# First expert batch peeled out of the batch loop on the tensor, scalar and vector engines, with zero-valued waits dropped

A Trainium2 kernel in raw Bass, reviewed for correctness before it was run.

## The reference

~~~python
import math
import jax, jax.numpy as jnp
from jax import lax
import numpy as np
D_MODEL = 1024
BATCH = 1
SEQ = 128
DEPTH = 1
DEC_BATCH = 1
DEC_SEQ = 256
PAST_LEN = 128
GRID_W = 64
D_S5 = 3 * D_MODEL // 4
S5_GROUP = 16
S5_GROUPS = D_S5 // S5_GROUP
S5_STATE = 64
N_DIR = 2
DT_MIN = 1e-3
DT_MAX = 1e-1
D_FNET = D_MODEL - D_S5
FNET_GROUPS = 4
FNET_GROUP = D_FNET // FNET_GROUPS
N_BRANCH = 2
D_IN = D_S5 + D_FNET + N_BRANCH * D_MODEL
N_EXPERTS = 64
TOP_K = 6
N_EXPERT_GROUPS = 8
TOPK_GROUPS = 4
D_EXPERT = D_MODEL // 4
D_SHARED = D_MODEL // 4
ROUTED_SCALE = 2.5
N_MOD = 6
EPS = 1e-6
kernel_name = "s5_fnet_moe_prefix_diffusion_step"
def rms_norm(x, g):
    xf = x.astype(jnp.float32)
    y = xf * lax.rsqrt(jnp.mean(xf * xf, axis=-1, keepdims=True) + EPS) * g.astype(jnp.float32)
    return y.astype(x.dtype)
def grid_pos_embed(n_tokens, dtype):
    rows = n_tokens // GRID_W
    r, col = jnp.meshgrid(jnp.arange(rows, dtype=jnp.float32),
                          jnp.arange(GRID_W, dtype=jnp.float32), indexing="ij")
    quarter = D_MODEL // 4
    omega = 1.0 / (10000.0 ** (jnp.arange(quarter, dtype=jnp.float32) / quarter))
    def emb(pos):
        a = pos.reshape(-1)[:, None] * omega
        return jnp.concatenate([jnp.sin(a), jnp.cos(a)], axis=-1)
    return jnp.concatenate([emb(r), emb(col)], axis=-1).astype(dtype)
def adaln(cond, w_ada, b_ada):
    m = jax.nn.silu(cond) @ w_ada + b_ada
    m = m.reshape(cond.shape[:-1] + (N_MOD, D_MODEL))
    return [jnp.expand_dims(m[..., i, :], -2) for i in range(N_MOD)]
def _cmul(ar, ai, br, bi):
    return ar * br - ai * bi, ar * bi + ai * br
def _ssm_combine(e1, e2):
    a1r, a1i, b1r, b1i = e1
    a2r, a2i, b2r, b2i = e2
    ar, ai = _cmul(a1r, a1i, a2r, a2i)
    tr, ti = _cmul(a2r, a2i, b1r, b1i)
    return ar, ai, tr + b2r, ti + b2i
def s5_discretize(lam_re, lam_im, log_dt, b_re, b_im):
    lr = jnp.minimum(lam_re.astype(jnp.float32), -1e-4)
    li = lam_im.astype(jnp.float32)
    dt = jnp.exp(log_dt.astype(jnp.float32))[..., None]
    mag = jnp.exp(lr * dt)
    ar = mag * jnp.cos(li * dt)
    ai = mag * jnp.sin(li * dt)
    den = lr * lr + li * li
    nr = ar - 1.0
    qr = (nr * lr + ai * li) / den
    qi = (ai * lr - nr * li) / den
    br = b_re.astype(jnp.float32)
    bi = b_im.astype(jnp.float32)
    bbr = qr[..., None] * br - qi[..., None] * bi
    bbi = qr[..., None] * bi + qi[..., None] * br
    return ar, ai, bbr, bbi
def s5_scan(abar_r, abar_i, bu_r, bu_i, reverse):
    L = bu_r.shape[1]
    a_r = jnp.broadcast_to(abar_r, (1, L) + abar_r.shape)
    a_i = jnp.broadcast_to(abar_i, (1, L) + abar_i.shape)
    return lax.associative_scan(_ssm_combine, (a_r, a_i, bu_r, bu_i), reverse=reverse, axis=1)
def s5_branch(u, h0_r, h0_i, lam_re, lam_im, log_dt, b_re, b_im, c_re, c_im, d_skip, w_glu):
    Bn, L, _ = u.shape
    uf = u.astype(jnp.float32)
    ug = uf.reshape(Bn, L, S5_GROUPS, S5_GROUP)
    ar, ai, bbr, bbi = s5_discretize(lam_re, lam_im, log_dt, b_re, b_im)
    y = d_skip.astype(jnp.float32) * uf
    fin_r, fin_i = [], []
    for d in range(N_DIR):
        bu_r = jnp.einsum("gph,blgh->blgp", bbr[d], ug)
        bu_i = jnp.einsum("gph,blgh->blgp", bbi[d], ug)
        acr, aci, h_r, h_i = s5_scan(ar[d], ai[d], bu_r, bu_i, reverse=(d == 1))
        if h0_r is None:
            last = -1 if d == 0 else 0
            fin_r.append(h_r[:, last])
            fin_i.append(h_i[:, last])
        else:
            tr, ti = _cmul(acr, aci, h0_r[:, d, None].astype(jnp.float32), h0_i[:, d, None].astype(jnp.float32))
            h_r = h_r + tr
            h_i = h_i + ti
        read = (jnp.einsum("ghp,blgp->blgh", c_re[d].astype(jnp.float32), h_r)
                - jnp.einsum("ghp,blgp->blgh", c_im[d].astype(jnp.float32), h_i))
        y = y + read.reshape(Bn, L, D_S5)
    g = jax.nn.gelu(y)
    out = (g * jax.nn.sigmoid(g @ w_glu.astype(jnp.float32))).astype(u.dtype)
    if h0_r is None:
        return out, jnp.stack(fin_r, axis=1), jnp.stack(fin_i, axis=1)
    return out, None, None
def fourier_branch(z):
    Bn, L, _ = z.shape
    zf = z.astype(jnp.float32).reshape(Bn, L, FNET_GROUPS, FNET_GROUP)
    f = jnp.real(jnp.fft.fft2(zf, axes=(1, 3), norm="ortho"))
    return f.reshape(Bn, L, D_FNET).astype(z.dtype)
def moe(h, w_router, router_bias, w1, w3, w2, ws1, ws3, ws2):
    x = h.reshape(-1, D_MODEL)
    T = x.shape[0]
    scores = jax.nn.sigmoid((x @ w_router).astype(jnp.float32))
    biased = scores + router_bias.astype(jnp.float32)
    grp = biased.reshape(T, N_EXPERT_GROUPS, N_EXPERTS // N_EXPERT_GROUPS)
    grp_score = jnp.sum(lax.top_k(grp, 2)[0], axis=-1)
    _, grp_idx = lax.top_k(grp_score, TOPK_GROUPS)
    grp_mask = jnp.sum(jax.nn.one_hot(grp_idx, N_EXPERT_GROUPS, dtype=jnp.float32), axis=1)
    exp_mask = jnp.repeat(grp_mask, N_EXPERTS // N_EXPERT_GROUPS, axis=1)
    masked = jnp.where(exp_mask > 0, biased, -jnp.inf)
    _, idx = lax.top_k(masked, TOP_K)
    w = jnp.take_along_axis(scores, idx, axis=-1)
    w = w / jnp.sum(w, axis=-1, keepdims=True) * ROUTED_SCALE
    gates = jnp.sum(jax.nn.one_hot(idx, N_EXPERTS, dtype=jnp.float32) * w[..., None], axis=1)
    a = jnp.einsum("td,edf->tef", x, w1)
    b = jnp.einsum("td,edf->tef", x, w3)
    act = jax.nn.silu(a) * b * gates[:, :, None].astype(x.dtype)
    routed = jnp.einsum("tef,efd->td", act, w2)
    shared = (jax.nn.silu(x @ ws1) * (x @ ws3)) @ ws2
    return (routed + shared).reshape(h.shape).astype(h.dtype)
def trunk_layer(x, cond, h0_r, h0_i, p):
    sh1, sc1, g1, sh2, sc2, g2 = adaln(cond, p["w_ada"], p["b_ada"])
    h = rms_norm(x, p["norm1_g"]) * (1.0 + sc1) + sh1
    proj = h @ p["w_in"]
    u_s5 = proj[..., :D_S5]
    u_f = proj[..., D_S5:D_S5 + D_FNET]
    gl = jax.nn.sigmoid(proj[..., D_S5 + D_FNET:].astype(jnp.float32))
    gl = gl.reshape(gl.shape[:-1] + (N_BRANCH, D_MODEL))
    y_s5, st_r, st_i = s5_branch(u_s5, h0_r, h0_i, p["lam_re"], p["lam_im"], p["log_dt"],
                                 p["b_re"], p["b_im"], p["c_re"], p["c_im"], p["d_skip"], p["w_glu"])
    y_f = fourier_branch(u_f)
    merged = gl[..., 0, :] * (y_s5 @ p["w_proj_s5"]) + gl[..., 1, :] * (y_f @ p["w_proj_f"])
    x = x + g1 * (merged.astype(x.dtype) @ p["w_out"])
    h = rms_norm(x, p["norm2_g"]) * (1.0 + sc2) + sh2
    x = x + g2 * moe(h, p["w_router"], p["router_bias"], p["w1"], p["w3"], p["w2"],
                     p["ws1"], p["ws3"], p["ws2"])
    return x, st_r, st_i
def setup_inputs(seed: int = 0) -> dict:
    key = jax.random.key(seed)
    ks = jax.random.split(key, 32)
    f32 = jnp.float32
    nrm = lambda k, s, sc: jax.random.normal(k, s, f32) * sc
    n_idx = jnp.arange(S5_STATE, dtype=f32)
    lam_shape = (DEPTH, N_DIR, S5_GROUPS, S5_STATE)
    return {
        "x_prompt": nrm(ks[0], (BATCH, SEQ, D_MODEL), 1.0),
        "x_sample": nrm(ks[1], (DEC_BATCH, DEC_SEQ, D_MODEL), 1.0),
        "state_s5_re": nrm(ks[2], (DEC_BATCH, DEPTH, N_DIR, S5_GROUPS, S5_STATE), 0.5),
        "state_s5_im": nrm(ks[3], (DEC_BATCH, DEPTH, N_DIR, S5_GROUPS, S5_STATE), 0.5),
        "c": nrm(ks[4], (DEC_BATCH, D_MODEL), 1.0),
        "c_ctx": nrm(ks[5], (D_MODEL,), 1.0),
        "w_ada": nrm(ks[6], (DEPTH, D_MODEL, N_MOD * D_MODEL), 0.5 * D_MODEL ** -0.5),
        "b_ada": nrm(ks[7], (DEPTH, N_MOD * D_MODEL), 0.02),
        "norm1_g": 1.0 + nrm(ks[8], (DEPTH, D_MODEL), 0.02),
        "norm2_g": 1.0 + nrm(ks[9], (DEPTH, D_MODEL), 0.02),
        "w_in": nrm(ks[10], (DEPTH, D_MODEL, D_IN), D_MODEL ** -0.5),
        "lam_re": -0.5 + nrm(ks[11], lam_shape, 0.01),
        "lam_im": math.pi * n_idx + nrm(ks[12], lam_shape, 0.01),
        "log_dt": jax.random.uniform(ks[13], (DEPTH, N_DIR, S5_GROUPS), f32,
                                     math.log(DT_MIN), math.log(DT_MAX)),
        "b_re": nrm(ks[14], (DEPTH, N_DIR, S5_GROUPS, S5_STATE, S5_GROUP), (2 * S5_GROUP) ** -0.5),
        "b_im": nrm(ks[15], (DEPTH, N_DIR, S5_GROUPS, S5_STATE, S5_GROUP), (2 * S5_GROUP) ** -0.5),
        "c_re": nrm(ks[16], (DEPTH, N_DIR, S5_GROUPS, S5_GROUP, S5_STATE), S5_STATE ** -0.5),
        "c_im": nrm(ks[17], (DEPTH, N_DIR, S5_GROUPS, S5_GROUP, S5_STATE), S5_STATE ** -0.5),
        "d_skip": nrm(ks[18], (DEPTH, D_S5), 1.0),
        "w_glu": nrm(ks[19], (DEPTH, D_S5, D_S5), D_S5 ** -0.5),
        "w_proj_s5": nrm(ks[20], (DEPTH, D_S5, D_MODEL), D_S5 ** -0.5),
        "w_proj_f": nrm(ks[21], (DEPTH, D_FNET, D_MODEL), D_FNET ** -0.5),
        "w_out": nrm(ks[22], (DEPTH, D_MODEL, D_MODEL), D_MODEL ** -0.5),
        "w_router": nrm(ks[23], (DEPTH, D_MODEL, N_EXPERTS), D_MODEL ** -0.5),
        "router_bias": nrm(ks[24], (DEPTH, N_EXPERTS), 0.01),
        "w1": nrm(ks[25], (DEPTH, N_EXPERTS, D_MODEL, D_EXPERT), D_MODEL ** -0.5),
        "w3": nrm(ks[26], (DEPTH, N_EXPERTS, D_MODEL, D_EXPERT), D_MODEL ** -0.5),
        "w2": nrm(ks[27], (DEPTH, N_EXPERTS, D_EXPERT, D_MODEL), D_EXPERT ** -0.5),
        "ws1": nrm(ks[28], (DEPTH, D_MODEL, D_SHARED), D_MODEL ** -0.5),
        "ws3": nrm(ks[29], (DEPTH, D_MODEL, D_SHARED), D_MODEL ** -0.5),
        "ws2": nrm(ks[30], (DEPTH, D_SHARED, D_MODEL), D_SHARED ** -0.5),
        "final_norm_g": 1.0 + nrm(ks[31], (D_MODEL,), 0.02),
    }
def reference(x_prompt, x_sample, state_s5_re, state_s5_im, c, c_ctx, w_ada, b_ada, norm1_g, norm2_g,
              w_in, lam_re, lam_im, log_dt, b_re, b_im, c_re, c_im, d_skip, w_glu, w_proj_s5, w_proj_f,
              w_out, w_router, router_bias, w1, w3, w2, ws1, ws3, ws2, final_norm_g):
    ctx = x_prompt
    lat = x_sample + grid_pos_embed(x_sample.shape[1], x_sample.dtype)[None]
    new_re, new_im = [], []
    for l in range(DEPTH):
        p = dict(w_ada=w_ada[l], b_ada=b_ada[l], norm1_g=norm1_g[l], norm2_g=norm2_g[l], w_in=w_in[l],
                 lam_re=lam_re[l], lam_im=lam_im[l], log_dt=log_dt[l], b_re=b_re[l], b_im=b_im[l],
                 c_re=c_re[l], c_im=c_im[l], d_skip=d_skip[l], w_glu=w_glu[l], w_proj_s5=w_proj_s5[l],
                 w_proj_f=w_proj_f[l], w_out=w_out[l], w_router=w_router[l], router_bias=router_bias[l],
                 w1=w1[l], w3=w3[l], w2=w2[l], ws1=ws1[l], ws3=ws3[l], ws2=ws2[l])
        ctx, st_r, st_i = trunk_layer(ctx, c_ctx, None, None, p)
        lat, _, _ = trunk_layer(lat, c, state_s5_re[:, l], state_s5_im[:, l], p)
        new_re.append(st_r)
        new_im.append(st_i)
    y_prompt = rms_norm(ctx, final_norm_g)
    y_sample = rms_norm(lat, final_norm_g)
    new_state_re = jnp.stack(new_re, axis=1).astype(x_prompt.dtype)
    new_state_im = jnp.stack(new_im, axis=1).astype(x_prompt.dtype)
    return (y_prompt, y_sample, new_state_re, new_state_im)
_drawn_inputs = setup_inputs
def setup_inputs(seed=0):
    import zlib
    import numpy as np
    out = dict(_drawn_inputs(seed))
    spreads = {}
    factors = {'norm1_g': 3.414, 'lam_re': 4.499, 'final_norm_g': 2.885}
    for name, (base, spread) in spreads.items():
        noise = np.random.default_rng([zlib.crc32(name.encode()), seed]).standard_normal(out[name].shape)
        drawn = base * np.exp(spread * noise) if base else spread * noise
        out[name] = __import__('jax').numpy.asarray(drawn.astype(out[name].dtype))
    for name, factor in factors.items():
        out[name] = (out[name] * factor).astype(out[name].dtype)
    return out
~~~

## The kernel before

This version passed the check below.

Parts that the change does not touch are left out, as marked.

~~~python
from contextlib import ExitStack
import numpy as np
import concourse.bass as bass
from concourse import mybir
F32 = mybir.dt.float32
I32 = mybir.dt.int32
ALU = mybir.AluOpType
ACT = mybir.ActivationFunctionType
AX_X = mybir.AxisListType.X
P = 128
D = 1024
CTX, LAT = 128, 256
TOK = CTX + LAT
NT = TOK // P
GRID_W = 64
KC = D // P
DS = 768
FT = DS // P
DF = 256
G, GH, NS = 48, 16, 64
Q = G // 2
DQ = 2 * Q
LC = 8
NC = TOK // LC
CC = CTX // LC
KW = (2 * LC - 1) * GH
E, TOPK, EG, EGS, EGK = 64, 6, 8, 8, 4
FE = 256
SL = 64
BATCH = 8
RING = 4
EPS = 1e-6
SCALE = 2.5
MAGIC = 1.5 * 2.0 ** 23
PI_A, PI_B, PI_C = 6.28125, 0.0019350051879882812, 3.0199157663701e-07
BIG = 1e30
C_ID, C_TRI, C_ONE, C_IOTA, C_M16, C_PAR, C_LOW = 0, 128, 256, 384, 448, 464, 496
N_CONST = 560
F_CTX, F_LAT, F_BC, F_BS = 0, 256, 1280, 1408
N_DFT = 1536
OUTS = dict(y_prompt=(1, CTX, D), y_sample=(1, LAT, D), st_re=(1, 1, 2, G, NS), st_im=(1, 1, 2, G, NS))
def shape_constants():
    p = np.arange(P)
    k = np.zeros((P, N_CONST), np.float32)
    k[:, C_ID:C_ID + P] = np.eye(P)
    k[:, C_TRI:C_TRI + P] = p[:, None] < p[None, :]
    k[:, C_ONE:C_ONE + P] = 1.0
    k[:, C_IOTA:C_IOTA + 64] = np.arange(64)
    k[:, C_M16:C_M16 + GH] = (p[:, None] % GH) == np.arange(GH)
    k[:, C_PAR:C_PAR + 32] = (p[:, None] // NS) == (np.arange(32) // GH)
    k[:, C_LOW:C_LOW + 64] = (np.arange(8)[:, None] > np.arange(8)[None, :]).reshape(-1)
    f = np.zeros((P, N_DFT))
    def dft(n):
# ... lines 54 to 64 left out
    def emb(pos):
        a = pos.astype(np.float32)[:, None] * omega
        return np.concatenate([np.sin(a), np.cos(a)], -1)
    t = np.arange(LAT)
    pos = np.concatenate([emb(t // GRID_W), emb(t % GRID_W)], -1).astype(np.float32)
    return k, f.astype(np.float32), pos
def build(nc, i, o):
    with ExitStack() as ctx:
        def sem(name):
            return ctx.enter_context(nc.semaphore(name))
        sb = ctx.enter_context(nc.sbuf_tensor("sb", [P, 53184], F32))
        bank = [ctx.enter_context(nc.psum_tensor(f"bank{n}", [P, 512], F32)) for n in range(8)]
# ... lines 77 to 91 left out
        ada_dram = nc.dram_tensor("ada_dram", [2, 6 * D], F32).ap()
# ... lines 93 to 96 left out
        BP = at(o_A, 12288).rearrange("p (r n s h) -> p r n s h", r=2, n=DQ, h=GH)
        CP = at(o_B, 12288).rearrange("p (r n s h) -> p r n s h", r=2, n=DQ, h=GH)
        KK = at(o_K, FT * KW).rearrange("p (f k) -> p f k", f=FT)
        hT = at(o_H, KC * TOK).rearrange("p (c t) -> p c t", c=KC)
        uT = at(o_U, FT * TOK).rearrange("p (f t) -> p f t", f=FT)
        Z = at(o_Z, 768).rearrange("p (j n) -> p j n", j=NT)
        NR = 5
# ... lines 104 to 132 left out
        LD, DT = rows[:, 21, 0:2], rows[:, 21, 4:6]
        CL = at(o_A + 3072, 12 * P).rearrange("p (f n) -> p f n", n=P)
        BL = at(o_V, 1536).rearrange("p (r n h) -> p r n h", r=2, h=GH)
        CT = at(o_V + 1536, 1536).rearrange("p (r n h) -> p r n h", r=2, h=GH)
# ... lines 137 to 143 left out
        def src_cond(name):
            v = i[name]
            v = v.rearrange("(a d) -> a d", a=1) if len(v.shape) == 1 else v
            return v.rearrange("a (p c) -> p (a c)", p=P)
        with nc.Block() as block:
            @block.sync
            def _(sp):
# ... lines 151 to 176 left out
            def _(pool):
# ... lines 178 to 192 left out
                for m in (0, 1, 2, 4):
                    av = a_pow[{0: 0, 1: 0, 2: 1, 4: 2}[m]]
                    w = max(m, 1)
                    for d in range(2):
                        for half in range(2):
# ... lines 198 to 204 left out
                            else:
                                src = [CP[:, r, qs, 8 - w:8, :] for r in range(2)]
                                dst = slice(8 - 2 * w, 8 - w)
                            flat = lambda v: v.rearrange("p n s h -> p n (s h)")
                            src = [flat(v) for v in src]
                            outs = [flat(CP[:, r, qs, dst, :]) for r in range(2)]
# ... lines 211 to 383 left out
            def _(dve):
# ... lines 385 to 394 left out
                dve.wait_ge(s_rows, 80)
                step(ts(LR, LR, -1e-4, None, ALU.min))
                dve.wait_ge(prm_act, 1)
                for a in range(2):
                    cols = slice(a * NS, (a + 1) * NS)
                    ts(TH[:, cols], LI[:, cols], DT[:, a:a + 1], None, ALU.mult)
                    ins = ts(XR[:, cols], LR[:, cols], DT[:, a:a + 1], None, ALU.mult)
                ins.then_inc(prm_dve, 1)
                dve.wait_ge(prm_dve, 1)
                step(ts(KQ, TH, 1.0 / (2 * np.pi), MAGIC, ALU.mult, ALU.add))
                step(ts(KQ, KQ, MAGIC, None, ALU.subtract))
                step(stt(out=RR, in0=KQ, scalar=-PI_A, in1=TH, op0=ALU.mult, op1=ALU.add))
                step(stt(out=RR, in0=KQ, scalar=-PI_B, in1=RR, op0=ALU.mult, op1=ALU.add))
                step(stt(out=RR, in0=KQ, scalar=-PI_C, in1=RR, op0=ALU.mult, op1=ALU.add))
                step(ts(RR, RR, 3.1415925, -3.1415925, ALU.min, ALU.max))
                ts(RH, RR, 0.5, None, ALU.mult).then_inc(prm_dve, 1)
                tt(DEN, LR, LR, ALU.mult)
                step(tt(T1, LI, LI, ALU.mult))
# ... lines 413 to 418 left out
                step(tt(AR, MG, CS, ALU.mult))
                step(ts(NRr, AR, 1.0, None, ALU.subtract))
                tt(T1, AI, LI, ALU.mult)
                step(tt(T2, NRr, LR, ALU.mult))
# ... lines 423 to 446 left out
                def norm(j):
# ... lines 448 to 452 left out
                    else:
                        ts(nst[:, 23:24], x[:, 0:1], 1.0, None, ALU.mult).then_inc(nrm_xt, 1)
                    dve.wait_ge(nrm_sq, j + 1)
                    ts(nst[:, 4 + j:5 + j], nst[:, j:j + 1], 1.0 / D, EPS, ALU.mult, ALU.add).then_inc(nrm_ms, 1)
                    dve.wait_ge(nrm_rt, j + 1)
                    step(nc.vector.reciprocal(nst[:, 12 + j:13 + j], nst[:, 8 + j:9 + j]))
                    ts(x, x, nst[:, 12 + j:13 + j], None, ALU.mult).then_inc(nrm_xn, 1)
                norm(0)
                norm(1)
# ... lines 462 to 467 left out
                dve.wait_ge(s_b, 32)
                flat = lambda v: v.rearrange("p n s h -> p n (s h)")
                def bp_level(d, m):
                    w = max(m, 1)
# ... lines 472 to 504 left out
        U = at(o_U, G * NC).rearrange("p (g k) -> p g k", g=G)
        V = at(o_V, 2 * DQ * NC).rearrange("p (r n k) -> p r n k", r=2, n=DQ)
        GLT = at(o_A, 16 * TOK).rearrange("p (m t) -> p m t", m=16)
        Sin = at(o_A + 6144, 2 * DQ * NC).rearrange("p (r n k) -> p r n k", r=2, n=DQ)
        Srev = at(o_S, 768).rearrange("p (b r n k) -> p b r n k", b=2, r=2, n=4)
        BT = at(o_T, 2048).rearrange("p (s x n) -> p s x n", s=4, x=4)
# ... lines 511 to 524 left out
        NUC = LC * FT // 4
        def uc_copy(b):
            f, half = divmod(b, 2)
            dst = Uc[:, D * f:D * f + D].rearrange("p (g s h) -> p s g h", g=8, h=GH)[:, 4 * half:4 * half + 4]
            return dst, bank[b % 2][0:NC, :].rearrange("p (s g h) -> p s g h", s=4, h=GH)
        with nc.Block() as block:
            @block.sync
            def _(sp):
# ... lines 533 to 675 left out
            def _(dve):
# ... lines 677 to 701 left out
                for j in range(32):
                    for ctx_seq in (True, False):
                        if ctx_seq and j >= CC or not ctx_seq and j == 31:
                            continue
                        s, x, sm = state[ctx_seq], (t1 if ctx_seq else t2), (scan_c if ctx_seq else scan_l)
# ... lines 707 to 717 left out
                        tt(s, s, x, ALU.add).then_inc(fin_ok if last else sm, 1)
                        if not last:
                            dve.wait_ge(sm, n + 4)
                            sv = s.rearrange("p r (d q) -> p r d q", d=2)
                            tf, tb = cols(S4, ctx_seq, j + 1)
                            nc.vector.tensor_copy(tf, sv[:, :, 0])
                            ins = nc.vector.tensor_copy(tb, sv[:, :, 1])
                            if not ctx_seq and j == 30:
                                ins.then_inc(scan_ok, 2)
                        if ctx_seq:
# ... lines 728 to 742 left out
        AT = at(o_H, FT * TOK).rearrange("p (f t) -> p f t", f=FT)
        yfT = at(o_H + FT * TOK, 2 * TOK).rearrange("p (f t) -> p f t", f=2)
        PQ = at(o_V, 4 * TOK).rearrange("p (f x t) -> p f x t", f=2, x=2)
# ... lines 746 to 750 left out
        X = at(o_W, NT * D).rearrange("p (j n) -> p j n", j=NT)
        H = at(o_W + 3072, NT * D).rearrange("p (j n) -> p j n", j=NT)
        ACC = at(o_W + 6144, NT * D).rearrange("p (j n) -> p j n", j=NT)
# ... lines 754 to 763 left out
        posM, GT, cnt, MS = [at(o_K + 2304 + 192 * k, n) for k, n in enumerate((192, 192, 64))] + [at(o_S + 768 - 192, 192)]
        by_tile = lambda v: v.rearrange("p (j e) -> p j e", j=NT)
        (w3_in, dft_in, x2_in, pos2_in, bc_in, wr_in, ws_in, ws2_in) = [sem(n) for n in (
            "w3_in", "dft_in", "x2_in", "pos2_in", "bc_in", "wr_in", "ws_in", "ws2_in")]
# ... lines 768 to 771 left out
        (sh_mm, sh_si, sh_ok, sy_mm, sy_ok, xp_ok) = [sem(n) for n in ("sh_mm", "sh_si", "sh_ok", "sy_mm", "sy_ok", "xp_ok")]
        with nc.Block() as block:
            @block.sync
            def _(sp):
# ... lines 776 to 940 left out
            def _(dve):
# ... lines 942 to 982 left out
                for j in range(NT):
# ... lines 984 to 987 left out
                    step(nc.vector.reciprocal(nst[:, 12 + j:13 + j], nst[:, 8 + j:9 + j]))
                    ts(xn[:, j], X[:, j], nst[:, 12 + j:13 + j], None, ALU.mult).then_inc(n2_xn, 1)
                dve.wait_ge(n2_T, 6)
                dve.wait_ge(n2_g, 1)
# ... lines 992 to 1007 left out
                mxv = mx.rearrange("p (g k) -> p g k", k=8)
                step(tt(gsc, mxv[:, :, 0], mxv[:, :, 1], ALU.add))
                gi = gsc.rearrange("p (j g) -> p j g", j=NT).unsqueeze(3).to_broadcast([P, NT, EG, EG])
                gj = gsc.rearrange("p (j g) -> p j g", j=NT).unsqueeze(2).to_broadcast([P, NT, EG, EG])
                r4 = lambda v: v.rearrange("p (j a b) -> p j a b", j=NT, a=EG)
                low = const[:, C_LOW:C_LOW + 64].rearrange("p (a b) -> p a b", a=EG).unsqueeze(1).to_broadcast([P, NT, EG, EG])
                tt(r4(gtm), gj, gi, ALU.is_gt)
                step(tt(r4(eqm), gj, gi, ALU.is_equal))
                step(tt(r4(eqm), r4(eqm), low, ALU.mult))
                step(tt(gtm, gtm, eqm, ALU.add))
                step(nc.vector.tensor_reduce(rnk, gtm.rearrange("p (g k) -> p g k", k=EG), AX_X, ALU.add))
                step(ts(gm, rnk, float(EGK), None, ALU.is_lt))
                step(ts(gneg, gm, BIG, -BIG, ALU.mult, ALU.add))
                g8 = lambda v: v.rearrange("p (g k) -> p g k", k=EGS)
                step(tt(g8(msk), g8(bi), gm.unsqueeze(2).to_broadcast([P, NT * EG, EGS]), ALU.mult))
                step(tt(g8(msk), g8(msk), gneg.unsqueeze(2).to_broadcast([P, NT * EG, EGS]), ALU.add))
                for j in range(NT):
                    ins = nc.vector.max(th8[:, 8 * j:8 * j + 8], msk[:, E * j:E * j + E])
                step(ins)
                for j in range(NT):
                    th = th8[:, 8 * j + TOPK - 1:8 * j + TOPK]
                    ts(gtm[:, E * j:E * j + E], msk[:, E * j:E * j + E], th, None, ALU.is_gt)
                    ins = ts(eqm[:, E * j:E * j + E], msk[:, E * j:E * j + E], th, None, ALU.is_equal)
                step(ins)
                step(nc.vector.tensor_reduce(ngt, by_tile(gtm), AX_X, ALU.add))
                ts(lim, ngt, -1.0, float(TOPK), ALU.mult, ALU.add)
                for j in range(NT):
                    ins = nc.vector.tensor_tensor_scan(cum[:, E * j:E * j + E], eqm[:, E * j:E * j + E], eqm[:, E * j:E * j + E],
                                                       0.0, ALU.add, ALU.bypass)
                step(ins)
                for j in range(NT):
                    ins = stt(out=cum[:, E * j:E * j + E], in0=cum[:, E * j:E * j + E], scalar=lim[:, j:j + 1],
                              in1=eqm[:, E * j:E * j + E], op0=ALU.is_le, op1=ALU.mult)
                step(ins)
                tt(MS, gtm, cum, ALU.add).then_inc(sel_ok, 1)
                dve.wait_ge(sel_ok, 1)
                step(tt(tmpE, sc, MS, ALU.mult))
                step(nc.vector.tensor_reduce(wsum, by_tile(tmpE), AX_X, ALU.add))
                step(nc.vector.reciprocal(wrec, wsum))
                for j in range(NT):
                    ts(GT[:, E * j:E * j + E], tmpE[:, E * j:E * j + E], wrec[:, j:j + 1], SCALE, ALU.mult, ALU.mult)
                dve.wait_ge(pos_mm, 1)
                step(stt(out=posM, in0=bank[0][:, 0:NT * E], scalar=1.0, in1=MS, op0=ALU.add, op1=ALU.mult))
                ts(posM, posM, 1.0, None, ALU.subtract)
                nc.vector.tensor_copy(cnt, bank[0][:, 3 * E:4 * E]).then_inc(pos_ok, 1)
        SLOTS = BATCH * SL
        MAXT = 40
        assert MAXT >= TOK * TOPK // (SL + 1) and MAXT % BATCH == 0 and MAXT <= E
        slot = [at(o_A + 6144 * k, 6144) for k in range(RING)]
        slot13 = [v[:, 0:4096].rearrange("p (w c n) -> p w c n", w=2, c=KC) for v in slot]
        slot2 = [v[:, 4096:6144].rearrange("p (f n) -> p f n", f=2) for v in slot]
        g2b = at(o_T, 2 * D).rearrange("p (r n) -> p r n", r=2)
        fin_g = at(o_W + 9216, D)
        XT = at(o_V, KC * SLOTS).rearrange("p (c s) -> p c s", c=KC)
        S = at(o_V + 4096, NT * SLOTS).rearrange("p (j s) -> p j s", j=NT)
        OH = at(o_V + 5632, 512)
        Y = at(o_H, 4 * D).rearrange("p (q n) -> p q n", q=4)
        hid = at(o_H + 4096, 512).rearrange("p (b f) -> p b f", b=2)
        hidT = at(o_H + 4608, 256).rearrange("p (f s) -> p f s", f=2)
        silu = at(o_H + 4864, FE)
        ST = at(o_K, 4 * TOK).rearrange("p (q t) -> p q t", q=4)
        Sg = at(o_K + 1536, 2 * TOK).rearrange("p (b j s) -> p b j s", b=2, j=NT)
        tmp512 = at(o_ch, 512)
        pm8, ga8 = misc[:, 384:408], misc[:, 408:432]
        n_ex, cum_ex, pfx = [at(o_const + C_TRI + E * k, E) for k in range(3)]
        posr = at(o_const + C_ONE + E, E)
        ids, idx_f = misc[0:1, 432:432 + MAXT + 1].bitcast(I32), misc[0:1, 480:480 + MAXT]
        k64, five = misc[:, 520:528], misc[0:1, 472:477]
        iota = const[:, C_IOTA:C_IOTA + E]
        gate_flat = at(o_K + 2496, 256)
        pos_flat = at(o_K + 2304, 256)
        w_in = [sem(f"expert_in{k}") for k in range(RING)]
        (fin_in, S_ok, g_mm, xa, xd, h_mm, silu_ok, hid_ok, hidT_mm, hidT_ok, y0_mm, w_used, ya, yd, sg_ok, st_mm, st_ok,
         sc_mm, acc_ok, pm_ok, tail_ok, tail_step, fin_step, x3_ok, fin_sq, fin_ms, fin_rt, y_ready, y_out) = [sem(n) for n in (
             "fin_in", "S_ok", "gather_mm", "xt_act", "xt_dve", "h_mm", "silu_ok", "hid_ok", "hidT_mm", "hidT_ok", "y0_mm",
             "w_used", "y_act", "y_dve", "sg_ok", "st_mm", "st_ok", "scatter_mm", "acc_ok", "pm_ok", "tail_ok", "tail_step",
             "fin_step", "x3_ok", "fin_sq", "fin_ms", "fin_rt", "y_ready", "y_out")]
        NB = E // BATCH
        def batches(eng, body):
            with eng.Fori(0, NB) as b:
                body(lambda per, off=0: b * per + off, b)
            eng.wait_ge(tail_ok, 1)
            more = eng.value_load(ids[0:1, 0:1], min_val=0, max_val=MAXT // BATCH)
            with eng.If(more > 0):
                with eng.Fori(0, more) as b:
                    body(lambda per, off=0: b * per + (NB * per + off), None)
            return more
        with nc.Block() as block:
            @block.sync
            def _(sp):
                w1 = i["w1"][0].rearrange("e (p c) n -> p e (c n)", c=KC)
                w3 = i["w3"][0].rearrange("e (p c) n -> p e (c n)", c=KC)
                w2 = i["w2"][0].rearrange("e (p c) n -> p e (c n)", c=2)
                def load(k, e):
                    for n, w in enumerate((w1, w3, w2)):
                        sp.dma_start(slot[k][:, 2048 * n:2048 * n + 2048], w[:, e, :]).then_inc(w_in[k], 16)
                for k in range(RING):
                    load(k, slice(k, k + 1))
                    if k == 0:
                        for r in range(2):
                            sp.dma_start(g2b[:, r, :], ada_dram[r, 5 * D:6 * D].partition_broadcast(P)).then_inc(fin_in, 16)
                        sp.dma_start(fin_g, i["final_norm_g"].partition_broadcast(P)).then_inc(fin_in, 16)
                with sp.Fori(0, E // RING - 1) as g:
                    for k in range(RING):
                        sp.wait_ge(w_used, g * RING + (k + 1))
                        load(k, bass.ds(g * RING + (RING + k), 1))
                sp.wait_ge(tail_ok, 1)
                more = sp.value_load(ids[0:1, 0:1], min_val=0, max_val=MAXT // BATCH)
                with sp.If(more > 0):
                    with sp.Fori(0, more) as b:
                        for k in range(BATCH):
                            e = sp.value_load(ids[0:1, bass.ds(b * BATCH + (k + 1), 1)], min_val=0, max_val=E - 1)
                            sp.wait_ge(w_used, b * BATCH + (E + k - RING + 1))
                            load(k % RING, bass.ds(e, 1))
                sp.wait_ge(y_ready, 1)
                sp.dma_start(o["y_prompt"][0], H[:, 0]).then_inc(y_out, 16)
                sp.wait_ge(y_ready, 3)
                sp.dma_start(o["y_sample"][0].rearrange("(j p) n -> p j n", p=P), H[:, 1:3]).then_inc(y_out, 16)
                sp.wait_ge(y_out, 32)
            @block.tensor
            def _(pe):
                def body(n, b):
                    def hidden(p):
                        if p == 0:
                            pe.wait_ge(xa, n(4, 4))
                            pe.wait_ge(xd, n(4, 4))
                        for a in range(2):
                            pe.wait_ge(w_in[(2 * p + a) % RING], n(96, 48 * ((2 * p + a) // RING + 1)))
                        pe.wait_ge(hid_ok, n(4, p - 1 if p >= 2 else 0))
                        for c in range(KC):
                            for a in range(2):
                                ins = nc.tensor.matmul(bank[2 + p % 2][64 * a:64 * a + 64, :],
                                                       XT[:, c, SL * (2 * p + a):SL * (2 * p + a + 1)],
                                                       slot13[(2 * p + a) % RING][:, :, c, :], start=c == 0, stop=c == KC - 1)
                        ins.then_inc(h_mm, 1)
                        pe.wait_ge(sg_ok, n(4, p + 1))
                        pe.wait_ge(st_ok, n(4, p))
                        for j in range(NT):
                            ins = nc.tensor.transpose(bank[7][:, j * P:(j + 1) * P], Sg[:, p % 2, j, :], ident)
                        ins.then_inc(st_mm, 1)
                    def down(p):
                        pe.wait_ge(hid_ok, n(4, p + 1))
                        for f in range(2):
                            ins = nc.tensor.transpose(bank[4][:, f * P:(f + 1) * P], hid[:, p % 2, f:FE:2], ident)
                        ins.then_inc(hidT_mm, 1)
                        pe.wait_ge(hidT_ok, n(4, p + 1))
                        pe.wait_ge(ya, n(4, p))
                        pe.wait_ge(yd, n(4, p))
                        for h in range(2):
                            for f in range(2):
                                for a in range(2):
                                    ins = nc.tensor.matmul(bank[5 + h][64 * a:64 * a + 64, :], hidT[:, f, 64 * a:64 * a + 64],
                                                           slot2[(2 * p + a) % RING][:, f, 512 * h:512 * h + 512],
                                                           start=f == 0, stop=f == 1)
                            ins.then_inc(*((y0_mm, 1) if h == 0 else (w_used, 2)))
                    pe.wait_ge(S_ok, n(1, 1 if b is not None else 2))
                    for c in range(KC):
                        if c < 2:
                            pe.wait_ge(acc_ok, n(6))
                        else:
                            pe.wait_ge((xa, xd)[c % 2], n(4, c // 2))
                        for j in range(NT):
                            ins = nc.tensor.matmul(bank[c % 2][:, :], H[:, j, c * P:(c + 1) * P], S[:, j, :],
                                                   start=j == 0, stop=j == NT - 1)
                        ins.then_inc(g_mm, 1)
                    hidden(0)
                    hidden(1)
                    down(0)
                    hidden(2)
                    down(1)
                    hidden(3)
                    down(2)
                    down(3)
                    pe.wait_ge(st_ok, n(4, 4))
                    pe.wait_ge(ya, n(4, 4))
                    pe.wait_ge(yd, n(4, 4))
                    for m in range(2 * NT):
                        j, h = divmod(m, 2)
                        if m >= 2:
                            pe.wait_ge(acc_ok, n(6, m - 1))
                        for p in range(4):
                            ins = nc.tensor.matmul(bank[m % 2][:, :], ST[:, p, j * P:(j + 1) * P], Y[:, p, 512 * h:512 * h + 512],
                                                   start=p == 0, stop=p == 3)
                        ins.then_inc(sc_mm, 1)
                batches(pe, body)
            @block.scalar
            def _(act):
                def body(n, _):
                    def first(p):
                        act.wait_ge(h_mm, n(4, p + 1))
                        act.wait_ge(hid_ok, n(4, p))
                        nc.scalar.activation(silu, bank[2 + p % 2][:, 0:FE], ACT.Silu).then_inc(silu_ok, 1)
                        act.wait_ge(st_mm, n(4, p + 1))
                        nc.scalar.activation(ST[:, p], bank[7][:, 0:TOK], ACT.Copy).then_inc(st_ok, 1)
                    def second(p):
                        act.wait_ge(hidT_mm, n(4, p + 1))
                        nc.scalar.activation(hidT.rearrange("p f s -> p (f s)"), bank[4][:, 0:2 * P], ACT.Copy).then_inc(hidT_ok, 1)
                        act.wait_ge(y0_mm, n(4, p + 1))
                        nc.scalar.activation(Y[:, p, 0:512], bank[5][:, :], ACT.Copy).then_inc(ya, 1)
                    for c in range(0, KC, 2):
                        act.wait_ge(g_mm, n(8, c + 1))
                        nc.scalar.activation(XT[:, c], bank[0][:, :], ACT.Copy).then_inc(xa, 1)
                    act.wait_ge(sc_mm, n(6))
                    first(0)
                    first(1)
                    second(0)
                    first(2)
                    second(1)
                    first(3)
                    second(2)
                    second(3)
                more = batches(act, body)
                act.wait_ge(fin_in, 48)
                for j in range(NT):
                    act.wait_ge(x3_ok, j + 1)
                    nc.scalar.activation(XT.rearrange("p c s -> p (c s)")[:, j * D:(j + 1) * D], X[:, j], ACT.Square,
                                         accum_out=nst[:, j:j + 1]).then_inc(fin_sq, 1)
                    act.wait_ge(fin_ms, j + 1)
                    nc.scalar.activation(nst[:, 8 + j:9 + j], nst[:, 4 + j:5 + j], ACT.Sqrt).then_inc(fin_rt, 1)
            @block.vector
            def _(dve):
                tt, ts, stt = nc.vector.tensor_tensor, nc.vector.tensor_scalar, nc.vector.scalar_tensor_tensor
                v8 = lambda v: v.rearrange("p (k s) -> p k s", k=BATCH)
                iota8 = iota.unsqueeze(1).to_broadcast([P, BATCH, SL])
                def slots():
                    for j in range(NT):
                        ins = tt(v8(S[:, j]), iota8, pm8[:, 8 * j:8 * j + 8].unsqueeze(2).to_broadcast([P, BATCH, SL]),
                                 ALU.is_equal)
                    ins.then_inc(S_ok, 1)
                def pick(cols_):
                    for j in range(NT):
                        nc.vector.tensor_copy(pm8[:, 8 * j:8 * j + 8], pos_flat[:, cols_(j)])
                    for j in range(NT):
                        ins = nc.vector.tensor_copy(ga8[:, 8 * j:8 * j + 8], gate_flat[:, cols_(j)])
                    ins.then_inc(pm_ok, 1)
                def body(n, b):
                    if b is None:
                        tail_slots(n)
                    for c in range(1, KC, 2):
                        dve.wait_ge(g_mm, n(8, c + 1))
                        nc.vector.tensor_copy(XT[:, c], bank[1][:, :]).then_inc(xd, 1)
                    def gated(p):
                        if p >= 2:
                            dve.wait_ge(st_mm, n(4, p - 1))
                        elif p == 0:
                            dve.wait_ge(st_mm, n(4))
                            dve.wait_ge(S_ok, n(1, 1 if b is not None else 2))
                        for j in range(NT):
                            g = ga8[:, 8 * j + 2 * p:8 * j + 2 * p + 2].unsqueeze(2).to_broadcast([P, 2, SL])
                            ins = tt(Sg[:, p % 2, j].rearrange("p (a s) -> p a s", a=2),
                                     S[:, j, 2 * SL * p:2 * SL * (p + 1)].rearrange("p (a s) -> p a s", a=2), g, ALU.mult)
                        ins.then_inc(sg_ok, 1)
                    def hidden(p):
                        dve.wait_ge(silu_ok, n(4, p + 1))
                        tt(hid[:, p % 2], silu, bank[2 + p % 2][:, FE:2 * FE], ALU.mult).then_inc(hid_ok, 1)
                    def down(p):
                        dve.wait_ge(w_used, n(8, 2 * p + 2))
                        if p == 0:
                            dve.wait_ge(sc_mm, n(6))
                        nc.vector.tensor_copy(Y[:, p, 512:1024], bank[6][:, :]).then_inc(yd, 1)
                    gated(0)
                    gated(1)
                    hidden(0)
                    gated(2)
                    hidden(1)
                    down(0)
                    gated(3)
                    if b is not None:
                        dve.wait_ge(sg_ok, n(4, 4))
                        pick(lambda j: bass.ds(b * BATCH + (j * E + BATCH), BATCH))
                        dve.wait_ge(pm_ok, n(1, 2))
                        slots()
                    hidden(2)
                    down(1)
                    hidden(3)
                    down(2)
                    down(3)
                    for m in range(2 * NT):
                        j, h = divmod(m, 2)
                        dve.wait_ge(sc_mm, n(6, m + 1))
                        dve.wait_ge(acc_ok, n(6, m if m else 0))
                        tt(ACC[:, j, 512 * h:512 * h + 512], ACC[:, j, 512 * h:512 * h + 512], bank[m % 2][:, :], ALU.add
                           ).then_inc(acc_ok, 1)
                TS = 18
                def tail_slots(n):
                    count = [0]
                    def step(ins):
                        count[0] += 1
                        ins.then_inc(tail_step, 1)
                        dve.wait_ge(tail_step, n(TS, count[0] - NB * TS))
                    kb = iota[:, 0:BATCH].unsqueeze(2).to_broadcast([P, BATCH, E])
                    row = lambda v: v.unsqueeze(1).to_broadcast([P, BATCH, E])
                    oh, t8 = OH.rearrange("p (k e) -> p k e", k=BATCH), tmp512.rearrange("p (k e) -> p k e", k=BATCH)
                    tt(oh, kb, row(pfx), ALU.is_ge)
                    step(tt(t8, kb, row(cum_ex), ALU.is_lt))
                    step(tt(oh, oh, t8, ALU.mult))
                    for j in range(NT):
                        step(stt(out=posr, in0=pfx, scalar=float(SL), in1=pos_flat[:, j * E:j * E + E], op0=ALU.mult, op1=ALU.add))
                        step(tt(t8, oh, row(posr), ALU.mult))
                        step(nc.vector.tensor_reduce(pm8[:, 8 * j:8 * j + 8], t8, AX_X, ALU.add))
                        step(tt(t8, oh, row(GT[:, j * E:j * E + E]), ALU.mult))
                        step(nc.vector.tensor_reduce(ga8[:, 8 * j:8 * j + 8], t8, AX_X, ALU.add))
                    ts(pfx, pfx, float(BATCH), None, ALU.subtract)
                    step(ts(cum_ex, cum_ex, float(BATCH), None, ALU.subtract))
                    assert count[0] == TS, count[0]
                    for j in range(NT):
                        ins = tt(pm8[:, 8 * j:8 * j + 8], pm8[:, 8 * j:8 * j + 8], k64, ALU.subtract)
                    ins.then_inc(pm_ok, 1)
                    dve.wait_ge(pm_ok, n(1, 2))
                    dve.wait_ge(g_mm, n(8))
                    slots()
                pick(lambda j: slice(j * E, j * E + BATCH))
                dve.wait_ge(pm_ok, 1)
                slots()
                steps = [0]
                def step(ins):
                    steps[0] += 1
                    ins.then_inc(fin_step, 1)
                    dve.wait_ge(fin_step, steps[0])
                step(ts(n_ex, cnt, float(SL), None, ALU.is_gt))
                for r in range(2, TOK // SL):
                    step(stt(out=n_ex, in0=cnt, scalar=float(SL * r), in1=n_ex, op0=ALU.is_gt, op1=ALU.add))
                step(nc.vector.tensor_tensor_scan(cum_ex, n_ex, n_ex, 0.0, ALU.add, ALU.bypass))
                ts(k64, iota[:, 0:BATCH], float(SL), float(SL), ALU.mult, ALU.add)
                step(tt(pfx, cum_ex, n_ex, ALU.subtract))
                who, lim_ = [at(o_H + MAXT * E * k, MAXT * E, slice(0, 1)).rearrange("p (k e) -> p k e", k=MAXT) for k in range(2)]
                item = iota[0:1, 0:MAXT].unsqueeze(2).to_broadcast([1, MAXT, E])
                row1 = lambda v: v[0:1].unsqueeze(1).to_broadcast([1, MAXT, E])
                tt(who, item, row1(pfx), ALU.is_ge)
                step(tt(lim_, item, row1(cum_ex), ALU.is_lt))
                step(tt(who, who, lim_, ALU.mult))
                step(tt(who, who, row1(iota), ALU.mult))
                nc.vector.tensor_reduce(idx_f, who, AX_X, ALU.add)
                step(ts(five, iota[0:1, 0:5], float(BATCH), cum_ex[0:1, E - 1:E], ALU.mult, ALU.is_lt))
                step(nc.vector.tensor_reduce(misc[0:1, 478:479], five, AX_X, ALU.add))
                nc.vector.tensor_copy(ids[:, 1:1 + MAXT], idx_f)
                nc.vector.tensor_copy(ids[:, 0:1], misc[0:1, 478:479]).then_inc(tail_ok, 1)
                more = batches(dve, body)
                dve.wait_ge(acc_ok, more * 6 + 6 * NB)
                dve.wait_ge(fin_in, 48)
                for j in range(NT):
                    r = 0 if j == 0 else 1
                    step(tt(ACC[:, j], ACC[:, j], g2b[:, r], ALU.mult))
                    tt(X[:, j], X[:, j], ACC[:, j], ALU.add).then_inc(x3_ok, 1)
                dve.wait_ge(x3_ok, 3)
                for j in range(NT):
                    dve.wait_ge(fin_sq, j + 1)
                    ts(nst[:, 4 + j:5 + j], nst[:, j:j + 1], 1.0 / D, EPS, ALU.mult, ALU.add).then_inc(fin_ms, 1)
                    dve.wait_ge(fin_rt, j + 1)
                    step(nc.vector.reciprocal(nst[:, 12 + j:13 + j], nst[:, 8 + j:9 + j]))
                    stt(out=H[:, j], in0=X[:, j], scalar=nst[:, 12 + j:13 + j], in1=fin_g, op0=ALU.mult, op1=ALU.mult
                        ).then_inc(y_ready, 1)
_INS = ("x_prompt", "x_sample", "state_s5_re", "state_s5_im", "c", "c_ctx", "w_ada", "b_ada", "norm1_g", "norm2_g",
        "w_in", "lam_re", "lam_im", "log_dt", "b_re", "b_im", "c_re", "c_im", "d_skip", "w_glu", "w_proj_s5", "w_proj_f",
        "w_out", "w_router", "router_bias", "w1", "w3", "w2", "ws1", "ws3", "ws2", "final_norm_g")
def kernel(**inputs):
    import concourse.bacc as bacc
    from concourse.bass_utils import run_bass_kernel_spmd
    nc = bacc.Bacc("TRN2", target_bir_lowering=False, num_devices=1)
    arrays = {name: np.ascontiguousarray(inputs[name]) for name in _INS}
    arrays.update(zip(("k_const", "k_dft", "k_pos"), shape_constants()))
    i = {name: nc.dram_tensor(name, a.shape, mybir.dt.from_np(a.dtype), kind="ExternalInput").ap() for name, a in arrays.items()}
    o = {name: nc.dram_tensor(name, shape, F32, kind="ExternalOutput").ap() for name, shape in OUTS.items()}
# ... lines 1371 to 1374 left out
~~~

## The change

The routed-expert phase runs eight batches of eight experts, and each engine walks them in a `Fori` with semaphore thresholds computed from the loop register. The change emits the first batch as straight-line code with constant thresholds and loops over the remaining seven. A helper, `wait_last`, leaves out waits on the preceding batch when their threshold is the constant zero. The body now receives `following`, the first expert of the next batch, so the vector engine can prepare the next slot matrix in both forms. The tail for overfull experts keeps its form.

~~~diff
--- before.py
+++ after.py
@@ -1082,11 +1082,15 @@
              "fin_in", "S_ok", "gather_mm", "xt_act", "xt_dve", "h_mm", "silu_ok", "hid_ok", "hidT_mm", "hidT_ok", "y0_mm",
              "w_used", "y_act", "y_dve", "sg_ok", "st_mm", "st_ok", "scatter_mm", "acc_ok", "pm_ok", "tail_ok", "tail_step",
              "fin_step", "x3_ok", "fin_sq", "fin_ms", "fin_rt", "y_ready", "y_out")]
         NB = E // BATCH
+        def wait_last(eng, s, value):
+            if not isinstance(value, int) or value > 0:
+                eng.wait_ge(s, value)
         def batches(eng, body):
-            with eng.Fori(0, NB) as b:
-                body(lambda per, off=0: b * per + off, b)
+            body(lambda per, off=0: off, BATCH)
+            with eng.Fori(0, NB - 1) as b:
+                body(lambda per, off=0: b * per + (per + off), b * BATCH + 2 * BATCH)
             eng.wait_ge(tail_ok, 1)
             more = eng.value_load(ids[0:1, 0:1], min_val=0, max_val=MAXT // BATCH)
             with eng.If(more > 0):
                 with eng.Fori(0, more) as b:
@@ -1125,24 +1129,24 @@
                 sp.dma_start(o["y_sample"][0].rearrange("(j p) n -> p j n", p=P), H[:, 1:3]).then_inc(y_out, 16)
                 sp.wait_ge(y_out, 32)
             @block.tensor
             def _(pe):
-                def body(n, b):
+                def body(n, following):
                     def hidden(p):
                         if p == 0:
                             pe.wait_ge(xa, n(4, 4))
                             pe.wait_ge(xd, n(4, 4))
                         for a in range(2):
                             pe.wait_ge(w_in[(2 * p + a) % RING], n(96, 48 * ((2 * p + a) // RING + 1)))
-                        pe.wait_ge(hid_ok, n(4, p - 1 if p >= 2 else 0))
+                        wait_last(pe, hid_ok, n(4, p - 1 if p >= 2 else 0))
                         for c in range(KC):
                             for a in range(2):
                                 ins = nc.tensor.matmul(bank[2 + p % 2][64 * a:64 * a + 64, :],
                                                        XT[:, c, SL * (2 * p + a):SL * (2 * p + a + 1)],
                                                        slot13[(2 * p + a) % RING][:, :, c, :], start=c == 0, stop=c == KC - 1)
                         ins.then_inc(h_mm, 1)
                         pe.wait_ge(sg_ok, n(4, p + 1))
-                        pe.wait_ge(st_ok, n(4, p))
+                        wait_last(pe, st_ok, n(4, p))
                         for j in range(NT):
                             ins = nc.tensor.transpose(bank[7][:, j * P:(j + 1) * P], Sg[:, p % 2, j, :], ident)
                         ins.then_inc(st_mm, 1)
                     def down(p):
@@ -1150,21 +1154,21 @@
                         for f in range(2):
                             ins = nc.tensor.transpose(bank[4][:, f * P:(f + 1) * P], hid[:, p % 2, f:FE:2], ident)
                         ins.then_inc(hidT_mm, 1)
                         pe.wait_ge(hidT_ok, n(4, p + 1))
-                        pe.wait_ge(ya, n(4, p))
-                        pe.wait_ge(yd, n(4, p))
+                        wait_last(pe, ya, n(4, p))
+                        wait_last(pe, yd, n(4, p))
                         for h in range(2):
                             for f in range(2):
                                 for a in range(2):
                                     ins = nc.tensor.matmul(bank[5 + h][64 * a:64 * a + 64, :], hidT[:, f, 64 * a:64 * a + 64],
                                                            slot2[(2 * p + a) % RING][:, f, 512 * h:512 * h + 512],
                                                            start=f == 0, stop=f == 1)
                             ins.then_inc(*((y0_mm, 1) if h == 0 else (w_used, 2)))
-                    pe.wait_ge(S_ok, n(1, 1 if b is not None else 2))
+                    pe.wait_ge(S_ok, n(1, 1 if following is not None else 2))
                     for c in range(KC):
                         if c < 2:
-                            pe.wait_ge(acc_ok, n(6))
+                            wait_last(pe, acc_ok, n(6))
                         else:
                             pe.wait_ge((xa, xd)[c % 2], n(4, c // 2))
                         for j in range(NT):
                             ins = nc.tensor.matmul(bank[c % 2][:, :], H[:, j, c * P:(c + 1) * P], S[:, j, :],
@@ -1191,12 +1195,12 @@
                         ins.then_inc(sc_mm, 1)
                 batches(pe, body)
             @block.scalar
             def _(act):
-                def body(n, _):
+                def body(n, following):
                     def first(p):
                         act.wait_ge(h_mm, n(4, p + 1))
-                        act.wait_ge(hid_ok, n(4, p))
+                        wait_last(act, hid_ok, n(4, p))
                         nc.scalar.activation(silu, bank[2 + p % 2][:, 0:FE], ACT.Silu).then_inc(silu_ok, 1)
                         act.wait_ge(st_mm, n(4, p + 1))
                         nc.scalar.activation(ST[:, p], bank[7][:, 0:TOK], ACT.Copy).then_inc(st_ok, 1)
                     def second(p):
@@ -1206,9 +1210,9 @@
                         nc.scalar.activation(Y[:, p, 0:512], bank[5][:, :], ACT.Copy).then_inc(ya, 1)
                     for c in range(0, KC, 2):
                         act.wait_ge(g_mm, n(8, c + 1))
                         nc.scalar.activation(XT[:, c], bank[0][:, :], ACT.Copy).then_inc(xa, 1)
-                    act.wait_ge(sc_mm, n(6))
+                    wait_last(act, sc_mm, n(6))
                     first(0)
                     first(1)
                     second(0)
                     first(2)
@@ -1239,20 +1243,20 @@
                         nc.vector.tensor_copy(pm8[:, 8 * j:8 * j + 8], pos_flat[:, cols_(j)])
                     for j in range(NT):
                         ins = nc.vector.tensor_copy(ga8[:, 8 * j:8 * j + 8], gate_flat[:, cols_(j)])
                     ins.then_inc(pm_ok, 1)
-                def body(n, b):
-                    if b is None:
+                def body(n, following):
+                    if following is None:
                         tail_slots(n)
                     for c in range(1, KC, 2):
                         dve.wait_ge(g_mm, n(8, c + 1))
                         nc.vector.tensor_copy(XT[:, c], bank[1][:, :]).then_inc(xd, 1)
                     def gated(p):
                         if p >= 2:
                             dve.wait_ge(st_mm, n(4, p - 1))
                         elif p == 0:
-                            dve.wait_ge(st_mm, n(4))
-                            dve.wait_ge(S_ok, n(1, 1 if b is not None else 2))
+                            wait_last(dve, st_mm, n(4))
+                            dve.wait_ge(S_ok, n(1, 1 if following is not None else 2))
                         for j in range(NT):
                             g = ga8[:, 8 * j + 2 * p:8 * j + 2 * p + 2].unsqueeze(2).to_broadcast([P, 2, SL])
                             ins = tt(Sg[:, p % 2, j].rearrange("p (a s) -> p a s", a=2),
                                      S[:, j, 2 * SL * p:2 * SL * (p + 1)].rearrange("p (a s) -> p a s", a=2), g, ALU.mult)
@@ -1262,20 +1266,20 @@
                         tt(hid[:, p % 2], silu, bank[2 + p % 2][:, FE:2 * FE], ALU.mult).then_inc(hid_ok, 1)
                     def down(p):
                         dve.wait_ge(w_used, n(8, 2 * p + 2))
                         if p == 0:
-                            dve.wait_ge(sc_mm, n(6))
+                            wait_last(dve, sc_mm, n(6))
                         nc.vector.tensor_copy(Y[:, p, 512:1024], bank[6][:, :]).then_inc(yd, 1)
                     gated(0)
                     gated(1)
                     hidden(0)
                     gated(2)
                     hidden(1)
                     down(0)
                     gated(3)
-                    if b is not None:
+                    if following is not None:
                         dve.wait_ge(sg_ok, n(4, 4))
-                        pick(lambda j: bass.ds(b * BATCH + (j * E + BATCH), BATCH))
+                        pick(lambda j: bass.ds(following + j * E, BATCH))
                         dve.wait_ge(pm_ok, n(1, 2))
                         slots()
                     hidden(2)
                     down(1)
@@ -1284,9 +1288,9 @@
                     down(3)
                     for m in range(2 * NT):
                         j, h = divmod(m, 2)
                         dve.wait_ge(sc_mm, n(6, m + 1))
-                        dve.wait_ge(acc_ok, n(6, m if m else 0))
+                        wait_last(dve, acc_ok, n(6, m))
                         tt(ACC[:, j, 512 * h:512 * h + 512], ACC[:, j, 512 * h:512 * h + 512], bank[m % 2][:, :], ALU.add
                            ).then_inc(acc_ok, 1)
                 TS = 18
                 def tail_slots(n):
~~~

## The check

The check is the build for the chip, then a run in the instruction-level simulator with its race detector on. The run must end, and the outputs must be finite and agree with the reference within bounds. The ways it can end:

A. it passes
B. a data race: two accesses to the same memory (SBUF, PSUM or DRAM) that nothing orders, a PSUM bank conflict among them
C. a semaphore race: a wait that different increments can meet, or an increment or clear that is not ordered with a wait and can change what the wait sees
D. deadlock or hang: instructions wait on each other for ever, whether the build finds the cycle, the simulator stops, or the run times out
E. NaN or inf turns up in an output or on the way
F. wrong values: finite, but they differ from the reference by more than the check allows
G. a read of memory that was never written or still holds another tile's data, or an access out of bounds
H. the build refuses the kernel: no space, an operand or instruction that the hardware rules do not allow, or a check of the builder such as low-precision accumulation
I. the chip stops the program with an error

## The review, before the run

**Trip numbering.** The peeled call uses `lambda per, off=0: off`, which is trip 0. The loop uses `b * per + (per + off)` for b = 0..6, which is trips 1..7. The tail keeps `b * per + (NB * per + off)`, and eight trips still precede it. Each lambda is called while its own `b` is live, so rebinding `b` in the tail loop does no harm.

**Skipped waits.** `wait_last` drops a wait only for a Python int that is not positive. In trip 0 these are:
- `acc_ok` n(6), `sc_mm` n(6) and `st_mm` n(4);
- `hid_ok` at 0 for p = 0 and 1 on PE, and for p = 0 on ACT;
- `st_ok`, `ya` and `yd` at p = 0;
- `acc_ok` at m = 0.

All were waits for at least 0, which order nothing. In the loop and the tail the value is a register expression, so the wait stays. The plain waits left in trip 0 are all positive: `n(4, p - 1)` only for p >= 2, `n(6, m - 1)` only for m >= 2, and `c // 2` only for c >= 2.

**S_ok and pm_ok.** The prologue `pick` and `slots` bring both to 1.
- Trip 0 waits for S_ok 1, picks, waits for pm_ok `n(1, 2)` = 2, and raises S_ok to 2.
- Loop b waits for S_ok b + 2 and pm_ok b + 3.
- After trip 7 both stand at 9. The first tail trip raises them to 10 and waits for `n(1, 2)` = 10.

**Next-batch columns.** The old start was `b * BATCH + (j * E + BATCH)`, giving 8, 16, ..., 64 plus 64j. The new start is 8 + 64j in trip 0, then 8b + 16 + 64j, ending at 64 + 64j for b = 6. The sequence is the same. The largest read is columns 192 to 199 of 256-wide views, as before. It falls on `GT` and `cnt`, which are written, and the resulting S is never gathered.

**Weight ring.** Slot k is awaited at 48 and 96 in trip 0, then at 96(b+1) + 48 and 96(b+1) + 96. The SP stream is unchanged and refills only after `w_used` reaches the matching count. PE still adds 8 per trip. No refill can satisfy an earlier wait.

**Per-trip totals.** g_mm 8, xa, xd, h_mm, sg_ok, st_mm, st_ok, hid_ok, ya and yd 4 each, sc_mm and acc_ok 6. Loop thresholds begin at exactly these values. The final `acc_ok` wait of `more * 6 + 6 * NB` still holds.

**Reuse in flight.**
- Banks 0 and 1 between trips are guarded by `acc_ok` at 6(b+1).
- Bank 7 is guarded by `st_ok` and Sg by `st_mm`.
- `silu` is guarded by `hid_ok` and Y by `sc_mm`.
- S is rewritten only after `sg_ok` reaches 4 for the trip. PE's transposes and DVE's XT copies come after the gathers in that chain.

**Scratch overlap in trip 0.** `who` and `lim_` share partition 0 of `o_H` with Y, hid, hidT and silu. DVE finishes with them before its first `xd` increment. PE `hidden(0)` waits for `xd` 4, and ACT's silu write waits for `h_mm`. That chain uses none of the removed waits.

**Leftover names.** Every use of the old parameter `b` inside the three bodies is now `following`. It is None only in the tail, so the `tail_slots` test is still right. Peeled code stays within each engine's stream, so program order is unchanged.

**Numerics and layout.** Matmul flags, shapes and order of accumulation are unchanged.

**Least trust.** `bass.ds(following + j * E, BATCH)` now gets a plain int in trip 0 and a two-stage register sum in the loop. A builder quirk there would be a refusal. Both forms have valid bounds, and the arithmetic is ordinary affine arithmetic.

Chances: A 92%, B 1.5%, C 1%, D 1%, E 0%, F 1%, G 0.5%, H 3%, I 0%.

Forecast: A.

## The result

The version passed the check.

## Which parts matter

Each of these was run through the same check:

- the change without its part at lines 1136 to 1144 (from `pe.wait_ge(hid_ok, n(4, p - 1 if p >= 2 else 0))`) of the kernel before: passed the check
- the change without its part at lines 1195 to 1210 (from `def body(n, _):`) of the kernel before: passed the check

## Why

The version passed, so the question is what keeps each risky place right.

**Trip numbers.** The peeled call passes `lambda per, off=0: off`, which is trip 0. The loop runs `NB - 1` = 7 times with `b * per + (per + off)`, which gives trips 1 to 7. The tail's `b * per + (NB * per + off)` starts at trip 8, as before. Two slips would have broken this. With `b * per + off` in the loop, its first pass would have repeated trip 0's thresholds, already met, and nothing would have held back its reads and overwrites. With `Fori(0, NB)` and no tail trips, PE would have waited for weights of a ninth fixed batch that the SP stream never loads: a hang. Both are by reading, not run.

**Dropped waits.** `wait_last` skips only when `isinstance(value, int)` holds and the value is not positive. In the loop and tail the value comes from a register, so `wait_last(pe, acc_ok, n(6))` still emits its wait. There it keeps the gather out of banks 0 and 1 until the vector engine has finished the previous trip's ACC adds. A test on `off` alone would have removed that guard in every trip and let PE write a bank while DVE reads it; not run.

The two runs with a part left out settle what the helper is worth on PE's `hid_ok` and `st_ok` waits and on the scalar engine's `hid_ok` and `sc_mm` waits. With plain `wait_ge` back in place, trip 0 carries waits for the constant 0, and the check still passes. Such a wait is accepted and orders nothing, so at those four waits the helper is tidying, not a repair. The same swap was not run for PE's `ya`, `yd` and `acc_ok` or for the vector engine.

**Next batch's columns.** `bass.ds(following + j * E, BATCH)` starts at 8 + 64j in trip 0. In the loop `b * BATCH + 2 * BATCH` gives 16 to 64, plus 64j. These are the old starts 8, 16, ..., 64. With `b * BATCH + BATCH`, batch 1 would have been gathered twice and the last batch never: finite but wrong values, not run. The last pick starts at 64 and reads up to column 199 of the 256-wide views, which lands on written `GT` and `cnt` data. That S is not gathered, because the tail waits for `S_ok` at `n(1, 2)`, after its own `slots()`.

**S, pm8 and ga8 reused.** Before `pick` and `slots` run, DVE has passed `dve.wait_ge(g_mm, n(8, c + 1))` at c = 7, so all eight gathers of the trip have read S. It has also passed `dve.wait_ge(sg_ok, n(4, 4))`, so its own Sg products are done with S and `ga8`. `S_ok` goes from 1 after the prologue to 2 in trip 0 and to 9 after trip 7, and each trip waits for its own value.

**Weights.** Each slot load adds 48. Trip 0 waits for 48 and 96, and loop trip b for 96(b+1) + 48 and 96(b+1) + 96. `w_used` grows by 8 per trip, and SP refills a slot only after the count that releases it.

**Totals.** The closing wait `more * 6 + 6 * NB` equals the `acc_ok` increments of 1 + 7 fixed trips plus the tail.

The evidence does not settle whether the tail ran with these inputs, nor whether the peel saves any time.

## On a chip

The pass covers order and values in the simulator and says nothing on speed. The Trainium skill, "Advanced Engine Details and Errata", gives most engines an instruction cache of two lines of 256 instructions, so the longer straight-line stream may cost fetch time that only a run on a chip would show. No chip run is shown.

## The review in hindsight

The forecast was right. What decided it was reducing the new form to trip numbers (0, then 1 to 7, then 8 onward) and comparing every threshold and column start with the old sequence, together with the remark that `wait_last` keeps any wait whose value is a register expression.

The claim that the removed waits "order nothing" fits the result, since the version passed without them; the two runs that put some of them back on PE and the scalar engine show that such waits are accepted and that the check passes either way.

One step was terse. On S the review says that S is rewritten only after `sg_ok` reaches 4, and then that PE's transposes and DVE's XT copies come after the gathers "in that chain". `sg_ok` is raised by DVE itself, so what it says about PE's reads of S rests on the waits DVE passes before raising it. The most direct of these is `dve.wait_ge(g_mm, n(8, c + 1))` at c = 7, which DVE passes earlier in the same trip. The step was right; quoting that line would have made it easier to check.

## What to carry to other kernels

When a first trip is peeled out of a register loop, write the trip numbers of the peeled part, the loop and any tail in one row, and check every threshold and data index against the old sequence. For a helper that drops waits, check that it drops only thresholds known at build time to be zero or below, and confirm that register thresholds still emit their waits. In the two runs with a part left out, constant-zero waits were accepted and the check still passed.
